# A change to a kernel

A Trainium2 kernel in Tile. Each change is traced through the code before it is run; then its result is given, and at the end why.

## The inputs

From the reference program:

~~~python
D_MODEL = 1024
BATCH = 1
SEQ = 256
DEPTH = 2
CTX_LEN = 256
GRID_W = 64
N_HEADS = 8
HEAD_DIM = 64
V_DIM = 2 * HEAD_DIM
QK_W = N_HEADS * 2 * HEAD_DIM
ATTN_WIDTH = N_HEADS * V_DIM
N_FGROUPS = 4
FGROUP_DIM = 128
FOURIER_WIDTH = N_FGROUPS * FGROUP_DIM
F_OFF = 2 * QK_W + ATTN_WIDTH
G_OFF = F_OFF + FOURIER_WIDTH
IN_WIDTH = G_OFF + 2 * D_MODEL
D_FF = 2816
AXIS_DIM = HEAD_DIM // 2
ROPE_BASE = 10000.0
Q_BLOCK = 128
N_MOD = 9
EPS = 1e-6
DEPTH_2 = 1
HEAD_DIM_A = 64
WIDTH_A = D_MODEL // 2
N_HEADS_A = WIDTH_A // HEAD_DIM_A
HEAD_DIM_B = 64
WIDTH_B = D_MODEL // 2
N_HEADS_B = WIDTH_B // HEAD_DIM_B
CONV_K = 5
CHUNK = 64
N_DIR = 2
N_GROUPS = 4
EXPERTS_PER_GROUP = 8
N_EXPERTS = N_GROUPS * EXPERTS_PER_GROUP
TOP_K = 2
D_EXPERT = D_MODEL // 4
N_MOD_2 = 6
NEG_INF = -1e30
SPLIT_WIDTHS = (3 * WIDTH_A, WIDTH_A, 2 * N_DIR * N_HEADS_A,
                2 * WIDTH_B, WIDTH_B, WIDTH_B, 2 * N_DIR * N_HEADS_B, 2 * D_MODEL)
D_IN = sum(SPLIT_WIDTHS)
def setup_inputs(seed=0):
    out = dict(first_inputs(seed))
    for name, value in second_inputs(seed + 1).items():
        if name != "x":
            out[name + "_2"] = value
    return out
def setup_inputs(seed=0):
    import zlib
    import numpy as np
    out = dict(_drawn_inputs(seed))
    spreads = {}
    factors = {'b_mod': 3.855,
     'b_gate': 8.0,
     'lam_params': 3.078,
     'subln_g': 2.938,
     'ada_b_2': 4.746,
     'norm_mix_g_2': 8.0,
     'norm_ffn_g_2': 8.0,
     'gdn_norm_g_2': 8.0,
     'mlstm_i_bias_2': 64.0,
     'mlstm_f_bias_2': 3.054,
     'mlstm_norm_g_2': 64.0,
     'final_norm_g_2': 8.107}
    for name, (base, spread) in spreads.items():
        noise = np.random.default_rng([zlib.crc32(name.encode()), seed]).standard_normal(out[name].shape)
        drawn = base * np.exp(spread * noise) if base else spread * noise
        out[name] = __import__('jax').numpy.asarray(drawn.astype(out[name].dtype))
    for name, factor in factors.items():
        out[name] = (out[name] * factor).astype(out[name].dtype)
    return out
~~~

## The kernel

This version passes the check below. Parts that the changes do not touch are left out, as marked.

~~~python
import math
from contextlib import ExitStack
import numpy as np
import concourse.bass as bass
import concourse.tile as tile
from concourse import mybir
F32 = mybir.dt.float32
F32R = mybir.dt.float32r
AF = mybir.ActivationFunctionType
OP = mybir.AluOpType
AX = mybir.AxisListType
PSUM = bass.MemoryType.PSUM
BF16 = mybir.dt.bfloat16
I32 = mybir.dt.int32
NE, CAP = 32, 64
BIG = -3.0e38
D = 1024
NK = D // 128
T = 512
S = 256
DFF = 2816
EPS = 1e-6
CTX, LAT = 0, 1
BOTH = slice(0, T)
LATS = slice(S, T)
def f32(ap):
    return ap.bitcast(F32)
class Kernel:
    def __init__(self, ctx, tc, A, NW=4, NTMP=6):
        self.tc, self.nc, self.A = tc, tc.nc, A
        e = ctx.enter_context
        self.cp = e(tc.tile_pool(name="const", bufs=1))
        self.wp = e(tc.tile_pool(name="w", bufs=NW))
        self.tp = e(tc.tile_pool(name="tmp", bufs=NTMP))
        self.pp = e(tc.tile_pool(name="ps", bufs=8, space=PSUM))
        nc = self.nc
        self.ident = self.cp.tile([128, 128], F32, name="ident")
# ... lines 38 to 40 left out
        self.ones = self.cp.tile([128, 128], F32, name="ones")
        nc.vector.memset(self.ones, 1.0)
        self.eps = self.cp.tile([128, 2], F32, name="eps")
        nc.vector.memset(self.eps[:, 0:1], EPS)
        nc.vector.memset(self.eps[:, 1:2], 4 * EPS)
        self.sel8 = self.cp.tile([128, 8], F32, name="sel8")
# ... lines 47 to 50 left out
    def block(self, n, nch):
        st = ExitStack()
        self.act = st.enter_context(self.tc.tile_pool(name=f"act{n}", bufs=nch))
        self.bp = st.enter_context(self.tc.tile_pool(name=f"blk{n}", bufs=1))
        return st
    def ch(self, dt=F32, name="ch"):
        return self.act.tile([128, T], dt, tag="ch", name=name)
    def tmp(self, dt=F32, name="t"):
        return self.tp.tile([128, T], dt, tag="t", name=name)
    def hf(self, dt=F32, name="h", w=S):
        return self.tp.tile([128, S + 4], dt, tag="h", name=name, bufs=12)[:, :w]
    def ps(self, name="ps"):
        return self.pp.tile([128, T], F32, tag="ps", name=name, bufs=4)
    def pa(self, name="pa"):
        return self.pp.tile([128, T], F32, tag="pa", name=name, bufs=4)
    def columns(self, parts, name):
# ... lines 67 to 74 left out
        pt = self.ps("pcol")
        nc.tensor.matmul(pt[:, :n], rows[:n, :128], self.ident[:n, :n], start=True, stop=True)
        out = self.cp.tile([128, n], F32, name=name)
        nc.vector.tensor_copy(out, pt[:, :n])
        return out
    def wraw(self, name="wraw"):
        return self.wp.tile([128, NK, 256], F32, tag="raw", name=name, bufs=3)
    def weights(self, src, k0, nk, c0, ncol=256, nsplit=2):
        nc = self.nc
        raw = self.wraw()[:, :nk, :ncol]
        hi = self.wp.tile([128, NK, 256], F32R, tag="w", name="whi")[:, :nk, :ncol]
        lo = self.wp.tile([128, NK, 256], F32R, tag="w", name="wlo")[:, :nk, :ncol]
        nc.sync.dma_start(raw, src[k0 * 128:(k0 + nk) * 128, c0:c0 + ncol].rearrange("(k p) c -> p k c", p=128))
        st = (nk + nsplit - 1) // nsplit
        for a in range(0, nk, st):
            b = min(nk, a + st)
            nc.scalar.copy(hi[:, a:b], raw[:, a:b])
            nc.vector.tensor_tensor(lo[:, a:b], raw[:, a:b], f32(hi[:, a:b]), op=OP.subtract)
        return hi, lo
    def mm3(self, ps, w, u, first, last):
        nc = self.nc
        (wh, wl), (uh, ul) = w, u
        nc.tensor.matmul(ps, wh, uh, start=first, stop=False)
        nc.tensor.matmul(ps, wh, ul, start=False, stop=False)
        nc.tensor.matmul(ps, wl, uh, start=False, stop=last)
    def ada_setup(self, ccols, nstream, name):
        nc = self.nc
        sc = self.cp.tile([128, nstream * NK], F32, name=name + "s")
        nc.scalar.activation(sc, ccols, AF.Silu)
        cm = self.cp.tile([128, NK, 32], F32, name=name)
        nc.vector.memset(cm, 0.0)
        for s in range(nstream):
            nc.vector.tensor_copy(cm[:, :, s], sc[:, s * NK:(s + 1) * NK])
        return cm
    def ada(self, cm, wsrc, i, bias, out):
        nc = self.nc
        acc = self.ps("pada")
        for q in range(4):
            w = self.wraw("wada").rearrange("p (k q) c -> p k (q c)", k=2)
            nc.sync.dma_start(w, wsrc[q * 256:(q + 1) * 256, i * D:(i + 1) * D].rearrange("(k p) c -> p k c", p=128))
            for k in range(2):
                for g in range(4):
                    nc.tensor.matmul(acc[32 * g:32 * g + 32, :256], cm[:, 2 * q + k, :],
                                     w[:, k, g * 256:(g + 1) * 256],
                                     start=(q == 0 and k == 0), stop=(q == 3 and k == 1))
        ev = self.tmp(name="eada")
        nc.scalar.copy(ev[:, :256], acc[:, :256])
        pt = self.ps("pada2")
        for j in range(2):
            nc.tensor.matmul(pt[:, 8 * j:8 * j + 8], ev[:, 128 * j:128 * j + 128], self.sel8, start=True, stop=True)
        for j in range(2):
            nc.vector.tensor_tensor(out[:, j::2, :], pt[:, 8 * j:8 * j + 8].rearrange("p (g s) -> p g s", s=2),
                                    bias[:, j:NK:2].unsqueeze(2).to_broadcast([128, 4, 2]), op=OP.add)
    def rstd(self, x, s, scale=None):
        nc = self.nc
        acc = self.hf(name="sqacc")
        nc.scalar.activation(acc, x[0][s], AF.Square)
        for c in range(1, NK):
            sq = self.hf(name="sq")
            nc.scalar.activation(sq, x[c][s], AF.Square)
            nc.vector.tensor_tensor(acc, acc, sq, op=OP.add)
        pt = self.ps("pst")[:, :S]
        nc.tensor.matmul(pt, self.ones, acc, start=True, stop=True)
        return self.rsqrt(pt, D)
    def rsqrt(self, sums, n, tag="rs", k=1):
# ... lines 140 to 143 left out
        else:
            y = self.tp.tile(sh, F32, tag=tag, name="rs_y", bufs=4)
            t = self.tp.tile(sh, F32, tag=tag, name="rs_t", bufs=4)
# ... lines 147 to 151 left out
    def modulated(self, x, gs, sh, streams):
        nc = self.nc
        r = {s: self.rstd(x, s) for s in streams}
        U = []
        for c in range(NK):
            hi, lo = self.ch(F32R, "uh"), self.ch(F32R, "ul")
            for s in streams:
                sl = slice(s * S, (s + 1) * S)
                t = self.hf(name="ut")
                nc.vector.scalar_tensor_tensor(t, x[c][s], gs[:, c, s:s + 1], r[s], op0=OP.mult, op1=OP.mult)
                nc.scalar.activation(hi[:, sl], t, AF.Identity, bias=sh[:, c, s:s + 1])
                nc.vector.scalar_tensor_tensor(lo[:, sl], t, sh[:, c, s:s + 1], f32(hi[:, sl]),
                                               op0=OP.add, op1=OP.subtract)
            U.append((hi, lo))
        return U
    def scale_cols(self, g, sc, name):
        nc = self.nc
        o = self.cp.tile([128, NK, 2], F32, name=name)
        nc.vector.scalar_tensor_tensor(o, sc, 1.0, g.unsqueeze(2).to_broadcast([128, NK, 2]),
                                       op0=OP.add, op1=OP.mult)
        return o
    def update(self, x, m, ps, gate, streams):
        for s in streams:
            sl = slice(s * S, (s + 1) * S)
            self.nc.vector.scalar_tensor_tensor(x[m][s], ps[:, sl], gate[:, m, s:s + 1], x[m][s],
                                                op0=OP.mult, op1=OP.add)
    def ffn(self, x, U, w_in, w_out, gate, streams):
        nc = self.nc
        sl = BOTH if len(streams) == 2 else LATS
        nchunk = DFF // 128
        for a in range(0, nchunk, 8):
            b = min(a + 8, nchunk)
            H = []
            for j in range(a, b, 2):
                W = [self.weights(w_in, 0, NK, off + j * 128) for off in (0, DFF)]
                P = [self.ps("pab") for _ in range(4)]
                def mms(i, k):
                    wi = W[i // 2]
                    c = (i % 2) * 128
                    self.mm3(P[i][:, sl], [t[:, k, c:c + 128] for t in wi], [t[:, sl] for t in U[k]],
                             k == 0, k == NK - 1)
                if j == 0:
                    for k in range(NK):
                        for i in range(4):
                            mms(i, k)
                else:
                    for i in (0, 2, 1, 3):
                        for k in range(NK):
                            mms(i, k)
                for i in range(2):
                    t = self.tmp(name="silu")
                    nc.scalar.activation(t[:, sl], P[i][:, sl], AF.Silu)
                    nc.vector.tensor_tensor(t[:, sl], t[:, sl], P[2 + i][:, sl], op=OP.mult)
                    hi, lo = self.ch(F32R, "hh"), self.ch(F32R, "hl")
                    nc.scalar.copy(hi[:, sl], t[:, sl])
                    nc.vector.tensor_tensor(lo[:, sl], t[:, sl], f32(hi[:, sl]), op=OP.subtract)
                    H.append((hi, lo))
            for c in range(4):
                w = self.weights(w_out, a, b - a, c * 256)
                for i in range(2):
                    p = self.ps("py")
                    for k in range(b - a):
                        self.mm3(p[:, sl], [t[:, k, i * 128:(i + 1) * 128] for t in w], [t[:, sl] for t in H[k]],
                                 k == 0, k == b - a - 1)
                    self.update(x, 2 * c + i, p, gate, streams)
    def load_x(self, ctx=True):
        nc = self.nc
        x = [(self.bp.tile([128, S], F32, name=f"xc{c}") if ctx else None, self.cp.tile([128, S], F32, name=f"xl{c}")) for c in range(NK)]
        rows = []
        for s, src in ((CTX, self.A["ctx"]), (LAT, self.A["x"])):
            for t in range(2):
                hs = [self.ch(name="xin") for _ in range(2)]
                for h in range(2):
                    nc.sync.dma_start(hs[h], src[0, t * 128:(t + 1) * 128, h * 512:(h + 1) * 512])
                rows.append(hs)
        for c in range(NK):
            p = self.ps("px")
            for t in range(4):
                nc.tensor.transpose(p[:, t * 128:(t + 1) * 128], rows[t][c // 4][:, (c % 4) * 128:(c % 4) * 128 + 128],
                                    self.ident)
            for s in range(0 if ctx else 1, 2):
                nc.scalar.copy(x[c][s], p[:, s * S:(s + 1) * S])
        return x
    def mixer_consts(self):
        nc = self.nc
        self.hcol = self.bp.tile([128, 8, 32], F32, name="hcol")
        nc.vector.memset(self.hcol, 0.0)
        for h in range(8):
            nc.vector.memset(self.hcol[:, h, h:h + 1], 1.0)
    def lam(self, l, lam_init):
        nc = self.nc
        lp = self.tmp(name="lp")
        src = self.A["lam_params"][l]
        nc.sync.dma_start(lp[:, :256], bass.AP(tensor=src.tensor, offset=src.offset, ap=[[0, 128], [1, 256]]))
        s = self.bp.tile([128, 4], F32, name=f"lam{l}")
# ... lines 247 to 251 left out
        nc.vector.tensor_tensor(s[:, 2:3], s[:, 0:1], s[:, 1:2], op=OP.subtract)
        nc.vector.tensor_scalar(s[:, 3:4], s[:, 2:3], float(lam_init), None, op0=OP.add)
        return s[:, 3:4]
    def gemm_t(self, src, U, nk, c0, nchunk, sl, done, first=False):
        for m in range(0, nchunk, 2):
            w = self.weights(src, 0, nk, c0 + m * 128)
            P = [self.ps("pg") for _ in range(2)]
            def mms(i, k):
                self.mm3(P[i][:, sl], [t[:, k, i * 128:(i + 1) * 128] for t in w], U[k], k == 0, k == nk - 1)
            if first and m == 0:
                for k in range(nk):
                    for i in range(2):
                        mms(i, k)
                for i in range(2):
                    done(m + i, P[i])
            else:
                for i in range(2):
                    for k in range(nk):
                        mms(i, k)
                    done(m + i, P[i])
            yield
    def gemm_rows(self, src, U, c0, ncol, toks, done, first=False):
        for c in range(0, ncol, 256):
            w = self.weights(src, 0, NK, c0 + c)
            P = {}
            def mms(t, k):
                u = [x[:, t * 128:(t + 1) * 128] for x in U[k]]
                self.mm3r(P[t], u, [x[:, k, :] for x in w], k == 0, k == NK - 1)
            if first and c == 0:
                for t in toks:
                    P[t] = self.ps("pr")[:, :256]
                for k in range(NK):
                    for t in toks:
                        mms(t, k)
                for t in toks:
                    done(t, c, P[t])
            else:
                for t in toks:
                    P[t] = self.ps("pr")[:, :256]
                    for k in range(NK):
                        mms(t, k)
                    done(t, c, P[t])
    def mm3r(self, ps, u, w, first, last):
        nc = self.nc
        (uh, ul), (wh, wl) = u, w
        nc.tensor.matmul(ps, uh, wh, start=first, stop=False)
        nc.tensor.matmul(ps, uh, wl, start=False, stop=False)
        nc.tensor.matmul(ps, ul, wh, start=False, stop=last)
    def split(self, src, sl, name):
        nc = self.nc
        hi, lo = self.ch(F32R, name + "h"), self.ch(F32R, name + "l")
        nc.scalar.copy(hi[:, sl], src)
        nc.vector.tensor_tensor(lo[:, sl], src, f32(hi[:, sl]), op=OP.subtract)
        return hi, lo
    def attend(self, h, Q, K, V, lam, q0, nkeys, out):
        nc = self.nc
        nkt = nkeys // 128
        P = []
        st = self.tp.tile([128, 8], F32, tag="st", name="st", bufs=8)
# ... lines 311 to 315 left out
        E = []
# ... lines 317 to 335 left out
    def mixer(self, x, U, l, last, lam_init, gcol, bg, gate, fill=lambda: None):
        nc, A = self.nc, self.A
        w = A["w_in"][l]
        qstreams = (LAT,) if last else (CTX, LAT)
        qsl = LATS if last else BOTH
        lam = self.lam(l, lam_init)
        gc = self.cp.tile([128, 1], F32, name=f"subg{l}")
        nc.vector.tensor_scalar(gc, gcol, float(1.0 - lam_init), None, op0=OP.mult)
        hb = self.cp.tile([128, 16], F32, name=f"hb{l}")
        nc.vector.tensor_scalar(hb, bg, 0.5, None, op0=OP.mult)
        hgate = self.cp.tile([128, NK, 2], F32, name=f"hgate{l}")
        nc.vector.tensor_scalar(hgate, gate, 0.5, None, op0=OP.mult)
        rope = self.bp.tile([128, T], F32, tag="rope", name="rope")
        nc.sync.dma_start(rope, A["rope"])
        cos, sin = rope[:, :S], rope[:, S:]
        Q, K = [], []
        cut = lambda X: [(a[:, qsl], b[:, qsl]) for a, b in X]
        UQ = cut(U)
        def qk(dst, streams, sc):
            def done(m, p):
                t = self.ch(name="qk")
                dst.append(t)
                if CTX in streams:
                    nc.scalar.activation(t[:, :S], p[:, :S], AF.Copy, scale=sc)
                r = self.tmp(name="rp")
                nc.scalar.activation(r[:, :S], p[:, LATS], AF.Copy, scale=sc)
                nc.vector.stream_shuffle(r[:, S:], r[:, :S], mask=[i ^ 16 for i in range(32)])
                nc.vector.tensor_tensor(t[:, LATS], r[:, :S], cos, op=OP.mult)
                nc.vector.tensor_tensor(r[:, S:], r[:, S:], sin, op=OP.mult)
                nc.vector.tensor_tensor(t[:, LATS], t[:, LATS], r[:, S:], op=OP.add)
            return done
        def pair(m):
            for _ in self.gemm_t(w, UQ, NK, m * 256, 2, qsl, qk(Q, qstreams, 0.125)):
                pass
            for _ in self.gemm_t(w, U, NK, 1024 + m * 256, 2, BOTH, qk(K, (CTX, LAT), 1.0)):
                pass
        V = [[self.ch(name="v") for _ in range(2)] for _ in range(4)]
        def vdone(t, c, p):
            nc.scalar.copy(V[t][c // 512][:, c % 512:c % 512 + 256], p)
        self.gemm_rows(w, U, 2048, 1024, range(4), vdone, first=True)
        Fr = {}
        def fdone(t, c, p):
            if c == 0:
                Fr[t] = self.ch(name="f")
            nc.scalar.copy(Fr[t][:, c:c + 256], p)
# ... lines 381 to 387 left out
        Y = [(self.ch(F32R, "yh"), self.ch(F32R, "yl")) for _ in range(4)]
# ... lines 389 to 402 left out
        GA, GF = [], []
        def gdone(dst, m0):
            def done(m, p):
                t = self.ch(name="gate")
                nc.scalar.activation(t[:, qsl], p[:, qsl], AF.Tanh, bias=hb[:, m0 + m:m0 + m + 1], scale=0.5)
                dst.append(t)
            return done
        def frdone(m, p):
            nc.vector.scalar_tensor_tensor(GF[m][:, qsl], GF[m][:, qsl], 1.0, p[:, qsl], op0=OP.add, op1=OP.mult)
        for _ in self.gemm_t(w, UQ, NK, 4608, 8, qsl, gdone(GF, 8)):
            pass
        for _ in self.gemm_t(A["w_four_out"][l], cut(Y), 4, 0, 8, qsl, frdone):
            pass
        O, ends = [], []
        pst = self.pa("pst")
        pair(1)
        def head_done(h, o):
            sq = self.tmp(name="sqo")
            nc.scalar.activation(sq[:, qsl], o[:, qsl], AF.Square)
            ends.append(nc.tensor.matmul(pst[:32, qsl], self.hcol[:, h, :], sq[:, qsl], start=(h == 0), stop=(h == 7)))
            if h in (1, 3):
                pair(2 + h // 2)
        prev = None
        for h in range(8):
            o = self.ch(name="o")
            O.append(o)
            for s in qstreams:
                for q0 in (s * S, s * S + 128):
                    u = self.attend(h, Q, K, V, lam, q0, T if s == LAT else S, o[:, q0:q0 + 128])
                    next(u)
                    if prev:
                        next(prev[0], None)
                        if prev[1] is not None:
                            head_done(*prev[1])
                    prev = (u, (h, o) if (s, q0) == (LAT, S + 128) else None)
        next(prev[0], None)
        head_done(*prev[1])
        fill()
        gates = self.gemm_t(w, UQ, NK, 3584, 8, qsl, gdone(GA, 0))
        for h in (3, 3, 5, 7):
            with self.tc.issue_after(ends[h].ins):
                next(gates)
        R = {s: self.rsqrt(pst[:32, s * S:(s + 1) * S], 128) for s in qstreams}
        ON = []
# ... lines 447 to 454 left out
        M = []
        def adone(m, p):
            t = self.tmp(name="mg")
            nc.vector.scalar_tensor_tensor(t[:, qsl], GA[m][:, qsl], 1.0, p[:, qsl], op0=OP.add, op1=OP.mult)
            nc.vector.tensor_tensor(t[:, qsl], t[:, qsl], GF[m][:, qsl], op=OP.add)
            M.append(self.split(t[:, qsl], qsl, "mg"))
        for _ in self.gemm_t(A["w_attn_out"][l], cut(ON), NK, 0, 8, qsl, adone, first=True):
            pass
        def odone(m, p):
            self.update(x, m, p, hgate, qstreams)
        for _ in self.gemm_t(A["w_o"][l], cut(M), NK, 0, 8, qsl, odone, first=True):
            pass
    def pair(self, dt=F32, name="pr"):
        return self.ch(dt, name).rearrange("p (a b) -> p a b", a=2)
    def tpair(self, dt=F32, name="tpr"):
        return self.tmp(dt, name).rearrange("p (a b) -> p a b", a=2)
    def sums(self, X, scale=None):
        nc = self.nc
        acc = self.hf(name="sqacc")
        for c in range(NK):
            sq = acc if c == 0 else self.hf(name="sq")
            nc.scalar.activation(sq, X[c], AF.Square, scale=1.0 if scale is None else scale[:, c:c + 1])
            if c:
                nc.vector.tensor_tensor(acc, acc, sq, op=OP.add)
        pt = self.ps("pst")[:, :S]
        nc.tensor.matmul(pt, self.ones, acc, start=True, stop=True)
        return pt
    def modulate2(self, X, r, gs, sh):
        nc = self.nc
        U = []
# ... lines 485 to 493 left out
        return U
    def final_and_mod(self, X, fg, gs, sh):
        nc = self.nc
        p1 = self.sums(X)
        p2 = self.sums(X, fg)
        r1 = self.rsqrt(p1, D)
        s2 = self.hf(name="s2")
        nc.vector.tensor_tensor(s2, p2, r1, op=OP.mult)
        nc.vector.tensor_tensor(s2, s2, r1, op=OP.mult)
        r2 = self.rsqrt(s2, D)
        for c in range(NK):
            nc.vector.scalar_tensor_tensor(X[c], X[c], fg[:, c:c + 1], r1, op0=OP.mult, op1=OP.mult)
        return self.modulate2(X, r2, gs, sh)
    def block2_consts(self):
        nc, A = self.nc, self.A
        c = self.bp
        self.scanm = c.tile([128, 2, S], F32, name="scanm")
        nc.sync.dma_start(self.scanm, A["scanm"])
        self.lvl = c.tile([128, 7, 2, 128], BF16, name="lvl")
        for l in range(0, 7, 2):
            n = min(2, 7 - l)
            t = self.tmp(name="lvlt").rearrange("p (l d c) -> p l d c", l=2, d=2)
            nc.sync.dma_start(t[:, :n], A["lvl"][:, l:l + n])
            nc.vector.tensor_copy(self.lvl[:, l:l + n], t[:, :n])
        self.blk = c.tile([128, 128], F32, name="blk")
        nc.sync.dma_start(self.blk, A["blk"])
        self.blk2 = c.tile([128, 2], F32, name="blk2")
        nc.sync.dma_start(self.blk2, A["blk2"])
        self.selm = c.tile([64, 2, 64], F32, name="selm")
        nc.sync.dma_start(self.selm, A["selm"])
        gp = c.tile([64, 4], F32, name="gatep")
        nc.vector.memset(gp, 0.0)
        nc.sync.dma_start(gp[:, 1:2], A["gsign"])
        for d in range(2):
            for r, n in ((16 * d, "gdn_dt_bias_2"), (32 + 16 * d, "mlstm_i_bias_2"), (40 + 16 * d, "mlstm_f_bias_2")):
                nc.sync.dma_start(gp[r:r + 8, 0:1], A[n][0, d].unsqueeze(1))
            nc.sync.dma_start(gp[16 * d:16 * d + 8, 2:3], A["gdn_a_log_2"][0, d].unsqueeze(1))
        nc.scalar.activation(gp[:, 2:3], gp[:, 2:3], AF.Exp)
        nc.vector.tensor_scalar(gp[:, 2:3], gp[:, 2:3], -1.0, None, op0=OP.mult)
        self.gatep = gp
    def gate_rows(self, U):
        nc, A = self.nc, self.A
        w_in = A["w_in_2"][0]
        raw = self.wraw()[:, :, :64]
        hi = self.wp.tile([128, NK, 256], F32R, tag="w", name="whi")[:, :, :64]
        lo = self.wp.tile([128, NK, 256], F32R, tag="w", name="wlo")[:, :, :64]
        for i, c0 in enumerate((2048, 4128)):
            nc.sync.dma_start(raw[:, :, 32 * i:32 * i + 32], w_in[:, c0:c0 + 32].rearrange("(k p) c -> p k c", p=128))
        nc.scalar.copy(hi, raw)
        nc.vector.tensor_tensor(lo, raw, f32(hi), op=OP.subtract)
# ... lines 544 to 547 left out
        sp, zz = (self.bp.tile([64, S], F32, name="g_" + n) for n in ("sp", "zz"))
# ... lines 549 to 577 left out
        cols = []
        for n, src in (("beta", y), ("im", ii), ("em", lf)):
# ... lines 580 to 582 left out
            o = self.bp.tile([128, 2, 64], F32, name="c_" + n)
# ... lines 584 to 599 left out
    def decay(self, row, src, d, bias):
# ... lines 601 to 603 left out
        E = self.tmp(name="E")
# ... lines 605 to 613 left out
        for jt, sl in full:
# ... lines 615 to 619 left out
    def products(self, KT, QT, hp, want):
        nc = self.nc
        out = []
        for X in want:
            p = self.ps("pkk")
            for jt in range(2):
                nc.tensor.matmul(p[:, jt * S:(jt + 1) * S], KT[hp, jt * 128:(jt + 1) * 128], X[hp, :], start=True, stop=True)
            out.append(p)
        return out
    def gdn_prep(self, h, kT, qT, sp, beta):
# ... lines 630 to 635 left out
        P = []
        bt = self.ch(name="Bt").rearrange("p (a b) -> p a b", b=128)
        off = self.tp.tile([128, 2, 128], F32, tag="off", name="off", bufs=3)
# ... lines 639 to 653 left out
    def inverses(self, Bs):
        nc = self.nc
        def mk(n):
            return self.bp.tile([128, 4, 128], F32, tag="iv", name=n, bufs=7)
        def mask(l, flip):
            m = self.lvl[:, l] if not flip else self.lvl[:, l, ::-1]
            return m.unsqueeze(2).to_broadcast([128, 2, 2, 128])
        def bank(n):
            return self.pa(n).rearrange("p (a b) -> p a b", b=128)
        four = lambda a: a.rearrange("p (d j) b -> p d j b", d=2)
        n = range(len(Bs))
        XT, X, R = [None for _ in n], [None for _ in n], [None for _ in n]
# ... lines 666 to 694 left out
    def gdn_out(self, h, state, XT, V, sqn, OA):
        nc = self.nc
        P, _, off = state
        hc = slice(64 * h, 64 * h + 64)
        W = self.tp.tile([128, 2, 2, 64], F32, tag="W", name="W", bufs=3)
# ... lines 700 to 707 left out
        r = self.tp.tile([128, 2, 64], F32, tag="Wr", name="Wr", bufs=3)
# ... lines 709 to 722 left out
    def mlstm_head(self, h, kT, qT, V, zz, im, em, OB):
# ... lines 724 to 739 left out
        dn = self.tp.tile([128, 2, 2], F32, tag="dn", name="dn", bufs=4)
        t = self.tp.tile([128, 2, 64], F32, tag="Wr", name="mt", bufs=3)
# ... lines 742 to 750 left out
    def head_norm(self, O, center):
        nc = self.nc
        for it in range(2):
            o = O[:, it]
            st = self.tp.tile([128, 8], F32, tag="hn", name="hn", bufs=6)
# ... lines 756 to 761 left out
            ss = self.tp.tile([128, 8], F32, tag="hn", name="hn", bufs=6)
            nc.vector.tensor_reduce(ss, sq, axis=AX.X, op=OP.add)
            r = self.rsqrt(ss, 64, tag="hn2")
            nc.vector.tensor_tensor(o, o, r.unsqueeze(2).to_broadcast([128, 8, 64]), op=OP.mult)
    def gated_t(self, O, gcols, gate, name, sig):
        nc = self.nc
        out = []
# ... lines 769 to 785 left out
    def mixer2(self, X, U, cw, mw, gA, gB, gate, more=lambda: None):
        nc, A = self.nc, self.A
        w = A["w_in_2"][0]
        sl = slice(0, S)
        sp, zz, (beta, im, em) = self.gate_rows(U)
        half = self.bp.tile([128, 16], F32, name="halves")
# ... lines 792 to 794 left out
        gate, gB, gA = half[:, 0:NK], half[:, 8:12], half[:, 12:13]
        def conv_group(c0, n, wc, name):
            out = []
            def done(m, p):
                if m % 2 == 0:
                    out.append(self.pair(name=name))
                self.conv(p[:, :S], [wc[:, k, m:m + 1] for k in range(5)], out[-1][:, m % 2])
            for _ in self.gemm_t(w, U, NK, c0, n, sl, done, first=(name == "ak")):
                pass
            return [o[:, a] for o in out for a in range(2)]
# ... lines 805 to 821 left out
        sqn = self.bp.tile([128, 2, 8], F32, name="sqn")
# ... lines 823 to 825 left out
        V = [self.ch(name="V") for _ in range(2)]
# ... lines 827 to 833 left out
        Vb = [self.bp.tile([128, 8, 65], F32, name=f"Vb{i}") for i in range(2)]
        for it in range(2):
            nc.gpsimd.memset(Vb[it][:, :, 64:65], 1.0)
        def bvdone(t, c, p):
            nc.scalar.copy(Vb[t][:, c // 64:c // 64 + 4, :64], p.rearrange("p (h c) -> p h c", h=4))
        self.gemm_rows(w, U, 3104, 512, range(2), bvdone)
        late = {}
        def tdone(name, silu=False):
            lst = late.setdefault(name, [])
            def done(m, p):
                if m % 2 == 0:
                    lst.append(self.pair(name=name))
                t = lst[-1][:, m % 2]
                nc.scalar.activation(t, p[:, :S], AF.Tanh, scale=0.5)
                if silu:
                    nc.vector.scalar_tensor_tensor(t, t, 1.0, p[:, :S], op0=OP.add, op1=OP.mult)
            return done
        def chain():
            for m in range(0, 16, 2):
                yield from self.gemm_t(w, U, NK, 4160 + m * 128, 2, sl, tdone("mg%d" % m))
            for m in range(0, 4, 2):
                yield from self.gemm_t(w, U, NK, 3616 + m * 128, 2, sl, tdone("bo%d" % m))
            for m in range(0, 4, 2):
                yield from self.gemm_t(w, U, NK, 1536 + m * 128, 2, sl, tdone("az%d" % m, True))
        fill = chain()
        OA = self.bp.tile([128, 2, 8, 64], F32, name="OA")
        OB = self.bp.tile([128, 2, 8, 64], F32, name="OB")
        for c in range(4):
            hs = (2 * c, 2 * c + 1)
            st = [self.gdn_prep(h, aK[c], aQ[c], sp, beta) for h in hs]
            XT = self.inverses([t[1] for t in st])
# ... lines 865 to 874 left out
        for _ in fill:
            pass
        flat = lambda n, cnt: [late["%s%d" % (n, m)][0][:, a] for m in range(0, cnt, 2) for a in range(2)]
        GA = self.gated_t(OA, [gA] * 4, flat("az", 4), "ga", False)
        GB = self.gated_t(OB, [gB[:, c:c + 1] for c in range(4)], flat("bo", 4), "gb", True)
        mg = flat("mg", 16)
        def adone(m, p):
            nc.vector.scalar_tensor_tensor(mg[m], mg[m], 1.0, p[:, :S], op0=OP.add, op1=OP.mult)
        for _ in self.gemm_t(A["w_branch_a_2"][0], GA, 4, 0, 8, sl, adone):
            pass
        Y = []
        def bdone(m, p):
            if m % 2 == 0:
                Y.append((self.pair(F32R, "yh"), self.pair(F32R, "yl")))
            hi, lo = Y[-1]
            a = m % 2
            t = self.hf(name="yt")
            nc.vector.scalar_tensor_tensor(t, mg[8 + m], 1.0, p[:, :S], op0=OP.add, op1=OP.mult)
            nc.vector.tensor_tensor(t, t, mg[m], op=OP.add)
            nc.scalar.copy(hi[:, a], t)
            nc.vector.tensor_tensor(lo[:, a], t, f32(hi[:, a]), op=OP.subtract)
        for _ in self.gemm_t(A["w_branch_b_2"][0], GB, 4, 0, 8, sl, bdone):
            pass
        YU = [(h[:, a], l[:, a]) for h, l in Y for a in range(2)]
        def odone(m, p):
            nc.vector.scalar_tensor_tensor(X[m], p[:, :S], gate[:, m:m + 1], X[m], op0=OP.mult, op1=OP.add)
        for _ in self.gemm_t(A["w_out_2"][0], YU, NK, 0, 8, sl, odone, first=True):
            pass
    def rows_of(self, parts, dt, name):
        nc = self.nc
        out = []
# ... lines 906 to 916 left out
    def wsl(self, dt=F32, name="ws"):
        return self.tp.tile([128, 2], F32, tag="ws", name=name, bufs=3)
    def moe_w(self, dt=F32, name="wm"):
        n = self.moe_n
        self.moe_n += 1
        n %= 7 + self.nwx
        if n < 3:
            return self.wraw("wm").rearrange("p k c -> p (k c)")
        if n < 7:
            return self.wp.tile([128, 2048], F32, tag="w", name="wm")
        return self.bp.tile([128, 2048], F32, tag="wx", name="wm", bufs=self.nwx)
    def first_of(self, out, x, m, wts, n):
        nc = self.nc
        v = self.tp.tile([128, 2], F32, tag="r2", name="fv", bufs=8)
        nc.vector.tensor_tensor(out, x, m.unsqueeze(2).to_broadcast([128, 2, n]), op=OP.is_equal)
        nc.vector.tensor_tensor(out, out, wts[:, :n].unsqueeze(1).to_broadcast([128, 2, n]), op=OP.mult)
        nc.vector.tensor_reduce(v, out, axis=AX.X, op=OP.max)
        nc.vector.tensor_tensor(out, out, v.unsqueeze(2).to_broadcast([128, 2, n]), op=OP.is_equal)
    def route(self, U):
        nc, A = self.nc, self.A
        raw = self.bp.tile([128, NK, 36], F32, name="rw")
        nc.sync.dma_start(raw[:, :, 0:4], A["router_group_2"][0].rearrange("(k p) c -> p k c", p=128))
        nc.sync.dma_start(raw[:, :, 4:36], A["router_expert_2"][0].rearrange("(k p) c -> p k c", p=128))
        hi, lo = (self.bp.tile([128, NK, 36], F32R, name="rw" + n) for n in "hl")
        nc.scalar.copy(hi, raw)
        nc.vector.tensor_tensor(lo, raw, f32(hi), op=OP.subtract)
# ... lines 943 to 946 left out
        b = lambda sh, n: self.bp.tile([128] + sh, F32, name="r_" + n)
        small = lambda n: self.tp.tile([128, 2], F32, tag="r2", name=n, bufs=8)
# ... lines 949 to 954 left out
        gm, gs = small("gm"), b([2], "gs")
# ... lines 956 to 959 left out
        nc.vector.tensor_reduce(gs, ge, axis=AX.X, op=OP.add)
# ... lines 961 to 978 left out
        nc.vector.tensor_tensor(w1, w1, gs, op=OP.mult)
# ... lines 980 to 986 left out
        for dst, src in ((self.comb, cw), (self.sel, o1)):
# ... lines 988 to 999 left out
        nr = self.tp.tile([128, 4], F32, tag="nr", name="nr", bufs=1)
# ... lines 1001 to 1005 left out
        self.rounds = self.bp.tile([128, 1], I32, name="rounds")
# ... lines 1007 to 1009 left out
    def moe_round(self, RH, RL, xr, gt2, T_):
        nc, A = self.nc, self.A
        wg, wu, wd = A["w_gate_2"][0], A["w_up_2"][0], A["w_down_2"][0]
        Y = [[T_(self.pa, "py%d%d" % (it, h)) for h in range(2)] for it in range(2)]
        for q in range(0, NE, 4):
            OH = T_(self.ch, "oh", F32R).rearrange("p (t e s) -> p t e s", t=2, e=4)
# ... lines 1016 to 1020 left out
            HG = []
# ... lines 1022 to 1043 left out
            for a in range(2):
                es = (q + 2 * a, q + 2 * a + 1)
                GU = []
# ... lines 1047 to 1054 left out
                WD = []
# ... lines 1056 to 1096 left out
    def moe(self, X, gs, sh, gate, gfin, out):
# ... lines 1098 to 1101 left out
        U = self.modulate2(X, r, gs, sh)
        self.route(U)
        RH = self.rows_of([f32(u[0]) for u in U], F32R, "rh")
        RL = self.rows_of([f32(u[1]) for u in U], F32R, "rl")
# ... lines 1106 to 1119 left out
        def fixed(f, name, dt=F32):
            if name not in kept:
                kept[name] = f(name) if f in (self.ps, self.pa) else f(dt, name=name)
            return kept[name]
# ... lines 1124 to 1128 left out
        for it in range(2):
            st = self.tp.tile([128, 4], F32, tag="fin", name="fin", bufs=2)
# ... lines 1131 to 1139 left out
    def run(self, out):
        nc, tc, A = self.nc, self.tc, self.A
        r2 = lambda ap: ap.rearrange("(r p) -> r p", p=128)
        cols = lambda lo, n, t: t[:, lo:lo + n]
# ... lines 1144 to 1150 left out
        mod = [[self.cp.tile([128, NK, 2], F32, name=f"mod{l}_{i}") for i in range(9)] for l in range(3)]
        def ada(l, *ids):
            for i in ids:
                if l < 2:
                    self.ada(cm, A["w_mod"][l], i, bias[l][:, 8 * i:8 * i + 8], mod[l][i])
                else:
                    self.ada(cm2, A["ada_w_2"][0], i, bias2[:, 8 * i:8 * i + 8], mod[2][i])
# ... lines 1158 to 1161 left out
        bg = [cols(96, 16, p1), cols(112, 16, p1)]
        p2 = self.columns([r2(A["ada_b_2"][0]), r2(A["c_2"][0]), r2(A["norm_mix_g_2"][0]), r2(A["norm_ffn_g_2"][0]),
                           r2(A["final_g"]), A["subln_g"], r2(A["mlstm_norm_g_2"][0])], "p2")
# ... lines 1165 to 1168 left out
        gA = self.cp.tile([128, 1], F32, name="gA")
        for i in range(2):
            nc.sync.dma_start(gA[64 * i:64 * i + 64], A["gdn_norm_g_2"][0].unsqueeze(1))
        def normed(l, i, streams, fill):
            gs = self.scale_cols(ng[l][:, 8 * i:8 * i + 8], mod[l][3 * i + 1], f"gs{l}_{i}")
            U = self.modulated(x, gs, mod[l][3 * i], streams)
            for f in fill:
                ada(*f)
            return U
        def half_gate(l, i):
            hg = self.cp.tile([128, NK, 2], F32, name=f"hg{l}_{i}")
            nc.vector.tensor_scalar(hg, mod[l][3 * i + 2], 0.5, None, op0=OP.mult)
            return hg
        both, lat = (CTX, LAT), (LAT,)
        for l in range(2):
            last = l == 1
            lam_init = 0.8 - 0.6 * math.exp(-0.3 * l)
            U = normed(l, 0, both, [(l, 2, 3, 4)])
            self.ffn(x, U, A["ffn_w_in"][l, 0], A["ffn_w_out"][l, 0], half_gate(l, 0), both)
            U = normed(l, 1, both, [(l, 5, 6)])
            self.mixer(x, U, l, last, lam_init, cols(80 + l, 1, p2), bg[l], mod[l][5],
                       lambda: ada(l, 7, 8))
            U = normed(l, 2, lat if last else both, [(l + 1, 0, 1)])
            self.ffn(x, U, A["ffn_w_in"][l, 1], A["ffn_w_out"][l, 1], half_gate(l, 2), lat if last else both)
        b1.close()
        X = [t[1] for t in x]
        b2 = self.block(2, 33)
        self.block2_consts()
        gs = self.scale_cols(cols(56, 8, p2), mod[2][1], "gs2_0")
        U = self.final_and_mod(X, cols(72, 8, p2), gs[:, :, 0], mod[2][0][:, :, 0])
        ada(2, 2, 3)
        self.mixer2(X, U, cols(0, 60, p3).rearrange("p (k m) -> p k m", k=5), cols(60, 40, p3).rearrange("p (k m) -> p k m", k=5),
                    gA, cols(82, 4, p2), mod[2][2][:, :, 0], lambda: ada(2, 4, 5))
        b2.close()
        b3 = self.block(3, 32)
        gs = self.scale_cols(cols(64, 8, p2), mod[2][4], "gs2_1")
        self.moe(X, gs[:, :, 0], mod[2][3][:, :, 0], mod[2][5][:, :, 0], A["final_norm_g_2"], out)
        b3.close()
# ... lines 1207 to 1247 left out
def shape_constants3():
    f = np.float32
    down8 = np.broadcast_to(np.arange(8, 0, -1, dtype=f), (128, 8)).copy()
    j, i = np.arange(128)[:, None], np.arange(128)[None]
    return dict(down8=down8, before=(j < i).astype(f))
def constants():
    return dict(**shape_constants(), **shape_constants2(), **shape_constants3())
def build(tc, A, out):
    with ExitStack() as ctx:
        Kernel(ctx, tc, A).run(out)
_INS = [
# ... lines 1259 to 1299 left out
def kernel(**inputs):
# ... lines 1301 to 1303 left out
    arrays, A = {}, {}
    data = {n: np.ascontiguousarray(inputs[n]) for n in _INS}
    for n, a in {**data, **constants()}.items():
        arrays[f"in_{n}_dram"] = a
        A[n] = nc.dram_tensor(f"in_{n}_dram", a.shape, mybir.dt.from_np(a.dtype), kind="ExternalInput").ap()
    out = nc.dram_tensor("out_0_dram", (1, S, D), F32, kind="ExternalOutput").ap()
# ... lines 1310 to 1314 left out
~~~

## The check

Each version is built for the chip and then run in the instruction-level simulator with its race detector on. The run must end, and the outputs must be finite and agree with the reference within bounds. A version can fail by a data race, a semaphore race, a deadlock, NaN or inf, wrong values, a read of memory that it has not written, or a refusal by the build. The simulator fills memory that was never written with NaN and refuses most reads of bytes that still belong to an earlier tile. Tile gives a tile its slot at its first write; tiles of one tag take their slots in the order in which the code first writes them, while other ready work may be reordered; a deadlock over slots is found when the kernel is built.

## Change 1, to the kernel above

~~~diff
--- before.py
+++ after.py
@@ -108,7 +108,7 @@
         return cm
     def ada(self, cm, wsrc, i, bias, out):
         nc = self.nc
-        acc = self.ps("pada")
+        acc = self.pa("pada")
         for q in range(4):
             w = self.wraw("wada").rearrange("p (k q) c -> p k (q c)", k=2)
             nc.sync.dma_start(w, wsrc[q * 256:(q + 1) * 256, i * D:(i + 1) * D].rearrange("(k p) c -> p k c", p=128))
@@ -119,7 +119,7 @@
                                      start=(q == 0 and k == 0), stop=(q == 3 and k == 1))
         ev = self.tmp(name="eada")
         nc.scalar.copy(ev[:, :256], acc[:, :256])
-        pt = self.ps("pada2")
+        pt = self.pa("pada2")
         for j in range(2):
             nc.tensor.matmul(pt[:, 8 * j:8 * j + 8], ev[:, 128 * j:128 * j + 128], self.sel8, start=True, stop=True)
         for j in range(2):
@@ -151,18 +151,17 @@
         return y
     def modulated(self, x, gs, sh, streams):
         nc = self.nc
-        r = {s: self.rstd(x, s) for s in streams}
-        U = []
-        for c in range(NK):
-            hi, lo = self.ch(F32R, "uh"), self.ch(F32R, "ul")
-            for s in streams:
-                sl = slice(s * S, (s + 1) * S)
+        U = [(self.ch(F32R, "uh"), self.ch(F32R, "ul")) for _ in range(NK)]
+        for s in streams:
+            sl = slice(s * S, (s + 1) * S)
+            r = self.rstd(x, s)
+            for c in range(NK):
+                hi, lo = U[c]
                 t = self.hf(name="ut")
-                nc.vector.scalar_tensor_tensor(t, x[c][s], gs[:, c, s:s + 1], r[s], op0=OP.mult, op1=OP.mult)
+                nc.vector.scalar_tensor_tensor(t, x[c][s], gs[:, c, s:s + 1], r, op0=OP.mult, op1=OP.mult)
                 nc.scalar.activation(hi[:, sl], t, AF.Identity, bias=sh[:, c, s:s + 1])
                 nc.vector.scalar_tensor_tensor(lo[:, sl], t, sh[:, c, s:s + 1], f32(hi[:, sl]),
                                                op0=OP.add, op1=OP.subtract)
-            U.append((hi, lo))
         return U
     def scale_cols(self, g, sc, name):
         nc = self.nc
@@ -175,7 +174,9 @@
             sl = slice(s * S, (s + 1) * S)
             self.nc.vector.scalar_tensor_tensor(x[m][s], ps[:, sl], gate[:, m, s:s + 1], x[m][s],
                                                 op0=OP.mult, op1=OP.add)
-    def ffn(self, x, U, w_in, w_out, gate, streams):
+    def parts(self, streams):
+        return [slice(s * S, (s + 1) * S) for s in streams]
+    def ffn(self, x, U, w_in, w_out, gate, streams, fill=lambda: None):
         nc = self.nc
         sl = BOTH if len(streams) == 2 else LATS
         nchunk = DFF // 128
@@ -184,20 +185,23 @@
             H = []
             for j in range(a, b, 2):
                 W = [self.weights(w_in, 0, NK, off + j * 128) for off in (0, DFF)]
+                if j % 4 == 2 or j == nchunk - 2:
+                    fill()
                 P = [self.ps("pab") for _ in range(4)]
-                def mms(i, k):
+                def mms(i, k, sl):
                     wi = W[i // 2]
                     c = (i % 2) * 128
                     self.mm3(P[i][:, sl], [t[:, k, c:c + 128] for t in wi], [t[:, sl] for t in U[k]],
                              k == 0, k == NK - 1)
                 if j == 0:
-                    for k in range(NK):
-                        for i in range(4):
-                            mms(i, k)
+                    for p in self.parts(streams):
+                        for k in range(NK):
+                            for i in range(4):
+                                mms(i, k, p)
                 else:
                     for i in (0, 2, 1, 3):
                         for k in range(NK):
-                            mms(i, k)
+                            mms(i, k, sl)
                 for i in range(2):
                     t = self.tmp(name="silu")
                     nc.scalar.activation(t[:, sl], P[i][:, sl], AF.Silu)
@@ -206,14 +210,18 @@
                     nc.scalar.copy(hi[:, sl], t[:, sl])
                     nc.vector.tensor_tensor(lo[:, sl], t[:, sl], f32(hi[:, sl]), op=OP.subtract)
                     H.append((hi, lo))
+            if a == 0:
+                gate = gate()
             for c in range(4):
                 w = self.weights(w_out, a, b - a, c * 256)
-                for i in range(2):
-                    p = self.ps("py")
-                    for k in range(b - a):
-                        self.mm3(p[:, sl], [t[:, k, i * 128:(i + 1) * 128] for t in w], [t[:, sl] for t in H[k]],
-                                 k == 0, k == b - a - 1)
-                    self.update(x, 2 * c + i, p, gate, streams)
+                tail = b == nchunk and c == 3
+                P = [self.ps("py") for _ in range(2)]
+                for p in self.parts(streams) if tail else [sl]:
+                    for i in range(2):
+                        for k in range(b - a):
+                            self.mm3(P[i][:, p], [t[:, k, i * 128:(i + 1) * 128] for t in w], [t[:, p] for t in H[k]],
+                                     k == 0, k == b - a - 1)
+                        self.update(x, 2 * c + i, P[i], gate, [s for s in streams if p in (sl, slice(s * S, (s + 1) * S))])
     def load_x(self, ctx=True):
         nc = self.nc
         x = [(self.bp.tile([128, S], F32, name=f"xc{c}") if ctx else None, self.cp.tile([128, S], F32, name=f"xl{c}")) for c in range(NK)]
@@ -252,22 +260,28 @@
         nc.vector.tensor_tensor(s[:, 2:3], s[:, 0:1], s[:, 1:2], op=OP.subtract)
         nc.vector.tensor_scalar(s[:, 3:4], s[:, 2:3], float(lam_init), None, op0=OP.add)
         return s[:, 3:4]
-    def gemm_t(self, src, U, nk, c0, nchunk, sl, done, first=False):
+    def gemm_t(self, src, U, nk, c0, nchunk, sl, done, first=False, tail=()):
         for m in range(0, nchunk, 2):
             w = self.weights(src, 0, nk, c0 + m * 128)
             P = [self.ps("pg") for _ in range(2)]
-            def mms(i, k):
-                self.mm3(P[i][:, sl], [t[:, k, i * 128:(i + 1) * 128] for t in w], U[k], k == 0, k == nk - 1)
+            def mms(i, k, sl):
+                self.mm3(P[i][:, sl], [t[:, k, i * 128:(i + 1) * 128] for t in w], [t[:, sl] for t in U[k]], k == 0, k == nk - 1)
             if first and m == 0:
                 for k in range(nk):
                     for i in range(2):
-                        mms(i, k)
+                        mms(i, k, sl)
                 for i in range(2):
                     done(m + i, P[i])
+            elif tail and m == nchunk - 2:
+                for p in tail:
+                    for i in range(2):
+                        for k in range(nk):
+                            mms(i, k, p)
+                        done(m + i, P[i], p)
             else:
                 for i in range(2):
                     for k in range(nk):
-                        mms(i, k)
+                        mms(i, k, sl)
                     done(m + i, P[i])
             yield
     def gemm_rows(self, src, U, c0, ncol, toks, done, first=False):
@@ -280,11 +294,12 @@
             if first and c == 0:
                 for t in toks:
                     P[t] = self.ps("pr")[:, :256]
-                for k in range(NK):
-                    for t in toks:
-                        mms(t, k)
-                for t in toks:
-                    done(t, c, P[t])
+                for ts in (0, 1), (2, 3):
+                    for k in range(NK):
+                        for t in ts:
+                            mms(t, k)
+                    for t in ts:
+                        done(t, c, P[t])
             else:
                 for t in toks:
                     P[t] = self.ps("pr")[:, :256]
@@ -349,8 +364,6 @@
         nc.sync.dma_start(rope, A["rope"])
         cos, sin = rope[:, :S], rope[:, S:]
         Q, K = [], []
-        cut = lambda X: [(a[:, qsl], b[:, qsl]) for a, b in X]
-        UQ = cut(U)
         def qk(dst, streams, sc):
             def done(m, p):
                 t = self.ch(name="qk")
@@ -365,7 +378,7 @@
                 nc.vector.tensor_tensor(t[:, LATS], t[:, LATS], r[:, S:], op=OP.add)
             return done
         def pair(m):
-            for _ in self.gemm_t(w, UQ, NK, m * 256, 2, qsl, qk(Q, qstreams, 0.125)):
+            for _ in self.gemm_t(w, U, NK, m * 256, 2, qsl, qk(Q, qstreams, 0.125)):
                 pass
             for _ in self.gemm_t(w, U, NK, 1024 + m * 256, 2, BOTH, qk(K, (CTX, LAT), 1.0)):
                 pass
@@ -409,9 +422,9 @@
             return done
         def frdone(m, p):
             nc.vector.scalar_tensor_tensor(GF[m][:, qsl], GF[m][:, qsl], 1.0, p[:, qsl], op0=OP.add, op1=OP.mult)
-        for _ in self.gemm_t(w, UQ, NK, 4608, 8, qsl, gdone(GF, 8)):
+        for _ in self.gemm_t(w, U, NK, 4608, 8, qsl, gdone(GF, 8)):
             pass
-        for _ in self.gemm_t(A["w_four_out"][l], cut(Y), 4, 0, 8, qsl, frdone):
+        for _ in self.gemm_t(A["w_four_out"][l], Y, 4, 0, 8, qsl, frdone):
             pass
         O, ends = [], []
         pst = self.pa("pst")
@@ -438,7 +451,7 @@
         next(prev[0], None)
         head_done(*prev[1])
         fill()
-        gates = self.gemm_t(w, UQ, NK, 3584, 8, qsl, gdone(GA, 0))
+        gates = self.gemm_t(w, U, NK, 3584, 8, qsl, gdone(GA, 0))
         for h in (3, 3, 5, 7):
             with self.tc.issue_after(ends[h].ins):
                 next(gates)
@@ -458,11 +471,11 @@
             nc.vector.scalar_tensor_tensor(t[:, qsl], GA[m][:, qsl], 1.0, p[:, qsl], op0=OP.add, op1=OP.mult)
             nc.vector.tensor_tensor(t[:, qsl], t[:, qsl], GF[m][:, qsl], op=OP.add)
             M.append(self.split(t[:, qsl], qsl, "mg"))
-        for _ in self.gemm_t(A["w_attn_out"][l], cut(ON), NK, 0, 8, qsl, adone, first=True):
+        for _ in self.gemm_t(A["w_attn_out"][l], ON, NK, 0, 8, qsl, adone, first=True):
             pass
-        def odone(m, p):
-            self.update(x, m, p, hgate, qstreams)
-        for _ in self.gemm_t(A["w_o"][l], cut(M), NK, 0, 8, qsl, odone, first=True):
+        def odone(m, p, part=None):
+            self.update(x, m, p, hgate, [s for s in qstreams if part in (None, slice(s * S, (s + 1) * S))])
+        for _ in self.gemm_t(A["w_o"][l], M, NK, 0, 8, qsl, odone, first=True, tail=self.parts(qstreams) if not last else ()):
             pass
     def pair(self, dt=F32, name="pr"):
         return self.ch(dt, name).rearrange("p (a b) -> p a b", a=2)
@@ -1169,12 +1182,13 @@
         gA = self.cp.tile([128, 1], F32, name="gA")
         for i in range(2):
             nc.sync.dma_start(gA[64 * i:64 * i + 64], A["gdn_norm_g_2"][0].unsqueeze(1))
-        def normed(l, i, streams, fill):
+        def normed(l, i, streams):
             gs = self.scale_cols(ng[l][:, 8 * i:8 * i + 8], mod[l][3 * i + 1], f"gs{l}_{i}")
-            U = self.modulated(x, gs, mod[l][3 * i], streams)
-            for f in fill:
-                ada(*f)
-            return U
+            return self.modulated(x, gs, mod[l][3 * i], streams)
+        queue = [(0, i) for i in range(2, 9)] + [(1, i) for i in range(9)] + [(2, i) for i in range(6)]
+        def more():
+            if queue:
+                ada(*queue.pop(0))
         def half_gate(l, i):
             hg = self.cp.tile([128, NK, 2], F32, name=f"hg{l}_{i}")
             nc.vector.tensor_scalar(hg, mod[l][3 * i + 2], 0.5, None, op0=OP.mult)
@@ -1183,22 +1197,20 @@
         for l in range(2):
             last = l == 1
             lam_init = 0.8 - 0.6 * math.exp(-0.3 * l)
-            U = normed(l, 0, both, [(l, 2, 3, 4)])
-            self.ffn(x, U, A["ffn_w_in"][l, 0], A["ffn_w_out"][l, 0], half_gate(l, 0), both)
-            U = normed(l, 1, both, [(l, 5, 6)])
-            self.mixer(x, U, l, last, lam_init, cols(80 + l, 1, p2), bg[l], mod[l][5],
-                       lambda: ada(l, 7, 8))
-            U = normed(l, 2, lat if last else both, [(l + 1, 0, 1)])
-            self.ffn(x, U, A["ffn_w_in"][l, 1], A["ffn_w_out"][l, 1], half_gate(l, 2), lat if last else both)
+            U = normed(l, 0, both)
+            self.ffn(x, U, A["ffn_w_in"][l, 0], A["ffn_w_out"][l, 0], lambda: half_gate(l, 0), both, more)
+            U = normed(l, 1, both)
+            self.mixer(x, U, l, last, lam_init, cols(80 + l, 1, p2), bg[l], mod[l][5])
+            U = normed(l, 2, lat if last else both)
+            self.ffn(x, U, A["ffn_w_in"][l, 1], A["ffn_w_out"][l, 1], lambda: half_gate(l, 2), lat if last else both, more)
         b1.close()
         X = [t[1] for t in x]
         b2 = self.block(2, 33)
         self.block2_consts()
         gs = self.scale_cols(cols(56, 8, p2), mod[2][1], "gs2_0")
         U = self.final_and_mod(X, cols(72, 8, p2), gs[:, :, 0], mod[2][0][:, :, 0])
-        ada(2, 2, 3)
         self.mixer2(X, U, cols(0, 60, p3).rearrange("p (k m) -> p k m", k=5), cols(60, 40, p3).rearrange("p (k m) -> p k m", k=5),
-                    gA, cols(82, 4, p2), mod[2][2][:, :, 0], lambda: ada(2, 4, 5))
+                    gA, cols(82, 4, p2), mod[2][2][:, :, 0])
         b2.close()
         b3 = self.block(3, 32)
         gs = self.scale_cols(cols(64, 8, p2), mod[2][4], "gs2_1")
~~~

### Trace

1. Hunks in order.
- `ada`: `acc` and `pt` move from PSUM tag `ps` (4 banks) to tag `pa` (4 banks).
- `modulated`: all eight (hi, lo) pairs are made first; the stream loop becomes outer; `r` is made per stream.
- `parts`: new helper that returns one column slice per stream.
- `ffn`: a `fill` callback; `mms` takes a slice; j == 0 runs per stream; `gate` becomes a callable, called once; the last output weight group runs per stream.
- `gemm_t`: slices `U[k]` itself; new `tail` branch.
- `gemm_rows`: the first group runs tokens (0,1), then (2,3).
- `mixer`: `cut` and `UQ` go; `odone` takes a part.
- `run`: the 22-entry `queue` and `more` replace the explicit `ada` calls.

2. `ada` on `pa`. Both tags have [128, 512] F32 tiles, one 2 KiB bank each, so capacity is equal. The four column groups write `acc[32 * g:32 * g + 32, :256]`, four different quadrants. The Trainium skill's PSUM page makes the zero region bank × written quadrants, so each group's start at q=0, k=0 clears only its own bits. `pt` gets two complete one-matmul groups, columns 0:8 and 8:16. The second start clears bits but leaves the data, and no later matmul adds to columns 0:8. The result is intact.

3. Who else holds `pa` while `ada` runs? In `mixer`, `pst = self.pa("pst")` lives across the heads, but the call now passes no fill, so its default does nothing. All queued `ada` calls are in `ffn`, which prints no other `pa`. Each call takes `acc`, frees it after `nc.scalar.copy(ev...)`, then takes `pt`, freed by the two adds. Four slots suffice; no cycle there.

4. `modulated`, stream 0: `rstd` writes one `sqacc` and seven `sq` tiles in tag `h` (12 slots), then `pst`, then `rsqrt`. For c=0, `t` is written, `hi[:, 0:256]` by ScalarE, `lo[:, 0:256]` by VectorE. This repeats to c=7. Stream 1 then does columns 256:512. First writes in tag `ch` are hi0, lo0, hi1 … lo7, the old order, and still sixteen tiles. Does `r` survive? Its readers precede stream 1's `rstd` in the code. Part of `rsqrt` is left out, but fewer results live at once than before. For `lat` only, columns 0:256 stay unwritten; step 9 checks the readers.

5. How often does `fill` run? j takes 0,2,…,20. `j % 4 == 2` gives 2,6,10,14,18, and `j == nchunk - 2` gives 20. That is six per `ffn`, 24 over four, against 7 + 9 + 6 = 22 entries; `if queue` absorbs the last two. By call:
- l=0 first ffn: (0,2)…(0,7).
- l=0 second ffn: (0,8),(1,0)…(1,4).
- l=1 first ffn: (1,5)…(1,8),(2,0),(2,1).
- l=1 second ffn: (2,2)…(2,5).

6. Is every `mod` written before its read? `gate = gate()` runs at a == 0 after j=2 and j=6, so two entries have gone.
- l=0 first: needs mod[0][2], the first entry.
- `normed(0,1)`: 3 and 4 written; mixer 5 written; `normed(0,2)`: 6 and 7 written.
- l=0 second gate: mod[0][8], written by the j=2 fill of that ffn.
- `normed(1,0)`: mod[1][0], mod[1][1] written; first gate mod[1][2] written later in the same list.
- `normed(1,1)`: 3, 4. Mixer: 5, written in l=1's first ffn. `normed(1,2)`: 6, 7. Gate: 8.
- Block 2 reads mod[2][0], [1], [2]; MoE reads 3, 4, 5. All written.
mod[0][0] and [1] were needed before any `normed` fill in the old code too, so their writer is in unprinted lines of `run` that the diff leaves alone. `half_gate` lambdas are called within the same iteration, so `l` is right.

7. Can the fill's weight tiles deadlock? At j=2 the tag `raw` (3 slots) gets two tiles from `weights`, then four `wada`. The two raws free after the split, which needs four `w` slots; those free when j=0's matmuls end, and they come earlier in code. Each `wada` then frees after its eight matmuls, which need only `cm` and the `pa` bank. j=4's raws come later. Tag `t` gets one `eada` tile, read by the two `pada2` matmuls, among six slots. Every wait points to earlier work.

8. j == 0 in `ffn`, both streams: for p=0:256, k=0..7 on four banks; then p=256:512. Does the second start=True lose the first half? It clears the bank's bits, yet the 0:256 group ended at k=7 and gets no further matmul; its data remain and Silu reads it. For `lat`, `parts` gives the single slice 256:512.

9. The output loop. Ordinary c: p = sl, `p in (sl, ...)` holds for every stream, so `update` handles both. On b == 22 and c == 3: p=0:256, i=0, then CTX update, i=1, CTX update; then p=256:512. Slice equality selects CTX only, then LAT only. VectorE reads bank P[0] columns 0:256 and TensorE later writes its columns 256:512: the same bank and quadrants, so disjoint bytes alone would not be safe. They belong to one tile, and Tile orders two engines on one bank within a tensor, so the matmul waits. The later start comes after the read. `lat` reads only columns 256:512 of U and H, which were written.

10. `gemm_t`. `mms` now slices. In `mixer`, U, Y and M entries are full 512-column tiles; ON was cut the same way, so `[:, qsl]` gives the old operand. K's call uses BOTH on full U. In `mixer2`, `sl` is 0:256; `YU` entries `h[:, a]` are [128, 256], so slicing is the identity. U there is also sliced as `x[:, t * 128:...]`, hence two-dimensional. `gated_t`'s and `modulate2`'s construction lines are left out; their outputs were already direct matmul operands against `P[i][:, 0:256]`.

11. The tail branch is used only by `w_o` with `last` false, m = 6. It calls `done(m + i, P[i], p)`, and `odone` accepts three arguments; other calls leave `part=None`, which selects all streams. Accumulation is as in step 9. Each x element gets exactly one update.

12. `gemm_rows` with first: the printed caller passes `range(4)`, so P has keys 0..3. Tokens 0,1 finish and evacuate, then 2,3, each in its own bank. The printed `mixer2` call with `range(2)` has no `first`. Another call may lie in left-out lines; with `first=True` and two tokens it would hit a missing key 2, but that cannot be inferred.

13. Names: `mms` closes over `P` and runs before `P` is rebound for the output loop. No printed attribute is called `parts`. `UQ` and `cut` have no remaining printed use; partly left-out lines of `mixer` could hold one. No SBUF tile is added.

14. Weighing: no printed fault. The riskiest new access is the half-bank second group beside a VectorE read of the other half, closed by Tile's same-bank ordering and by the first group ending before the second start. The other risk, a `mod` column read before its deferred write, is closed by the counts in steps 5 and 6. The forecast is that the version passes, with residual doubt only in unprinted callers.

Verdict before the run: it passes the check (chance of passing: 88 in 100).

### Result

The version passed the check.

## Why change 1 passed

A near version read memory that it had not written, or went out of bounds:

~~~text
RuntimeError: Attempt to read data for sbuf tensor mod0_2_206 (id: 41) accessed memory that's uninitialized
~~~

From that version to this one:

~~~diff
--- before.py
+++ after.py
@@ -211,4 +211,6 @@
                     nc.vector.tensor_tensor(lo[:, sl], t[:, sl], f32(hi[:, sl]), op=OP.subtract)
                     H.append((hi, lo))
+            if a == 0:
+                gate = gate()
             for c in range(4):
                 w = self.weights(w_out, a, b - a, c * 256)
@@ -1197,9 +1199,9 @@
             lam_init = 0.8 - 0.6 * math.exp(-0.3 * l)
             U = normed(l, 0, both)
-            self.ffn(x, U, A["ffn_w_in"][l, 0], A["ffn_w_out"][l, 0], half_gate(l, 0), both, more)
+            self.ffn(x, U, A["ffn_w_in"][l, 0], A["ffn_w_out"][l, 0], lambda: half_gate(l, 0), both, more)
             U = normed(l, 1, both)
             self.mixer(x, U, l, last, lam_init, cols(80 + l, 1, p2), bg[l], mod[l][5])
             U = normed(l, 2, lat if last else both)
-            self.ffn(x, U, A["ffn_w_in"][l, 1], A["ffn_w_out"][l, 1], half_gate(l, 2), lat if last else both, more)
+            self.ffn(x, U, A["ffn_w_in"][l, 1], A["ffn_w_out"][l, 1], lambda: half_gate(l, 2), lat if last else both, more)
         b1.close()
         X = [t[1] for t in x]
~~~

The riskiest place is the gate column, whose writer moved into the callee. `queue` begins at `(0, 2)`, and `more` pops it only when `fill()` first runs inside `ffn`, at j == 2. `half_gate(0, 0)` reads `mod[0][2]`.

The near version wrote `half_gate(l, 0)` as an argument. Python therefore traced that multiply before `ffn` had issued any `ada`, and nothing in code order had written the tile. The message names `mod0_2`, exactly this tile; the differing lines are the argument and the missing `gate = gate()`.

Here `lambda: half_gate(l, 0)` delays the read to `if a == 0: gate = gate()`. That stands after the a == 0 loop, where j = 2 and j = 6 have popped two entries, and before the first `update`. The second l = 0 call needs `mod[0][8]`, the seventh entry, popped at that call's j == 2, so its lambda is needed too; the near run stopped earlier, so that is not run. For l = 1 the gates are popped in earlier calls.

The rule, that a tile's write must precede its read in the code, comes from the check's terms and the message.

On a chip. No chip run of this version is shown, and a pass in the simulator leaves that open.

The trace in hindsight. The forecast was right. Steps 5 and 6 decided it: six fills per `ffn`, 24 calls for 22 entries, two popped before `gate = gate()`, and every `mod` index matched with its pop. Recounted, these hold. Step 14 put the half-bank access first and the deferred `mod` read second; the near version failed on the latter. Steps 4, 6, 10, 12 and 13 touched left-out lines of `rsqrt`, `run`, `modulate2`, `gated_t` and `mixer`. The pass settles, for the simulator, the doubts about a missing key in `gemm_rows`, a leftover `UQ` or `cut`, and the writers of `mod[0][0]` and `mod[0][1]`.

To carry over. When a producer is moved into a callback that a function runs part-way through, check that every argument derived from its output is computed after the callback's matching call, counting the queue's pops up to the first read.
